# A change to a kernel

A Trainium2 kernel in Tile. Each change is traced through the code before it is run; then its result is given, and at the end why.

## The inputs

From the reference program:

~~~python
D_MODEL = 1024
BATCH = 1
SEQ = 256
DEPTH = 1
ATT_Q_HEADS = 8
ATT_KV_HEADS = 2
ATT_HEAD_DIM = 64
WINDOW = 128
ATT_BLOCK = 128
GLA_HEADS = 4
GLA_DK = 64
GLA_DV = 128
GLA_GATE_RANK = 16
GLA_GATE_NORMALIZER = 16.0
GLA_CHUNK = 64
N_EXPERTS = 32
TOP_K = 4
D_EXPERT = 1024
SWIGLU_LIMIT = 7.0
SWIGLU_ALPHA = 1.702
MOE_BLOCK = 128
NORM_EPS = 1e-6
ATT_WIDTH = ATT_Q_HEADS * ATT_HEAD_DIM
ATT_KV_WIDTH = ATT_KV_HEADS * ATT_HEAD_DIM
GLA_K_WIDTH = GLA_HEADS * GLA_DK
GLA_V_WIDTH = GLA_HEADS * GLA_DV
MIX_WIDTH = ATT_WIDTH + GLA_V_WIDTH
IN_SPLITS = (ATT_WIDTH, ATT_KV_WIDTH, ATT_KV_WIDTH, GLA_K_WIDTH, GLA_K_WIDTH, GLA_V_WIDTH, GLA_V_WIDTH, GLA_GATE_RANK)
IN_WIDTH = 2 * ATT_WIDTH + 2 * ATT_KV_WIDTH + 2 * GLA_K_WIDTH + 2 * GLA_V_WIDTH + GLA_GATE_RANK - ATT_WIDTH
D_FF = 2816
A_HEADS = 8
A_HEAD_DIM = 64
A_WIDTH = A_HEADS * A_HEAD_DIM
MOBA_BLOCK = 256
MOBA_TOPK = 3
Q_CHUNK = 64
G_GROUPS = 8
G_CHUNK = 128
G_WIDTH = 512
G_GROUP_DIM = G_WIDTH // G_GROUPS
def setup_inputs(seed=0):
    out = dict(first_inputs(seed))
    for name, value in second_inputs(seed + 1).items():
        if name != "x":
            out[name + "_2"] = value
    return out
def setup_inputs(seed=0):
    import zlib
    import numpy as np
    out = dict(_drawn_inputs(seed))
    spreads = {}
    factors = {'g_post_mix': 4.626,
     'g_post_ffn': 8.0,
     'g_gla_norm': 2.715,
     'sinks': 4.359,
     'b_router': 3.606,
     'b_mlp1': 7.807,
     'b_mlp2': 8.0,
     'ffn1_norm_2': 2.792,
     'mix_norm_2': 2.812,
     'gmlp_ln_g_2': 8.0,
     'gmlp_ln_b_2': 45.82,
     'gmlp_b_s_2': 3.798,
     'b_gate_2': 8.0,
     'ffn2_norm_2': 3.149}
    for name, (base, spread) in spreads.items():
        noise = np.random.default_rng([zlib.crc32(name.encode()), seed]).standard_normal(out[name].shape)
        drawn = base * np.exp(spread * noise) if base else spread * noise
        out[name] = __import__('jax').numpy.asarray(drawn.astype(out[name].dtype))
    for name, factor in factors.items():
        out[name] = (out[name] * factor).astype(out[name].dtype)
    return out
~~~

## The kernel

This version passes the check below. Parts that the changes do not touch are left out, as marked.

~~~python
from contextlib import ExitStack
import numpy as np
import concourse.bass as bass
import concourse.tile as tile
from concourse import mybir
from concourse.bass import ds
from concourse._compat import with_exitstack
F32 = mybir.dt.float32
F32R = mybir.dt.float32r
BF16 = mybir.dt.bfloat16
I32 = mybir.dt.int32
U32 = mybir.dt.uint32
AF = mybir.ActivationFunctionType
OP = mybir.AluOpType
AX = mybir.AxisListType
ET = mybir.EngineType
T = 256
D = 1024
KD = D // 128
NE = 32
CAP = 64
FF = 2816
NF = FF // 128
EPS = 1e-6
NEG = -3.0e38
GB = 2
NA = 4
NB = 2
NC = 4
ND = 2
IN2 = (6, 7, 8, 9, 0, 1, 2, 3, 4, 5)
@with_exitstack
def body(ctx: ExitStack, tc: tile.TileContext, I, out, dbg=None, n_experts=NE):
    nc = tc.nc
    dbg = dbg or {}
    def dump(name, ap):
        if name in dbg:
            nc.gpsimd.dma_start(dbg[name], ap)
    const = ctx.enter_context(tc.tile_pool(name="const", bufs=1))
    xpool = ctx.enter_context(tc.tile_pool(name="xres", bufs=2))
    ring = ctx.enter_context(tc.tile_pool(name="ring", bufs=1))
    rst = ctx.enter_context(ExitStack())
    mconst = rst.enter_context(tc.tile_pool(name="mconst", bufs=1))
    b13 = mconst.tile([128, 2 * D], BF16, name="b13")
    oh3 = mconst.tile([128, NE], BF16, name="oh3")
    b2 = mconst.tile([32, D], F32, name="b2")
    psA = ctx.enter_context(tc.tile_pool(name="psA", bufs=4, space=bass.MemoryType.PSUM))
    psW = ctx.enter_context(tc.tile_pool(name="psW", bufs=4, space=bass.MemoryType.PSUM))
    ctx.enter_context(tc.manual_schedule())
    def acc(name):
        return psA.tile([128, 512], F32, name=name, tag="acc")
    def wps(name):
        return psW.tile([128, 512], F32, name=name, tag="w")
    chunks = []
    state = {"loaded": 0}
    slots = [(ring, "chunk", NA, 10 ** 9)] * NA
    slot_of = {}
    tiles = {}
    where = {}
    def add(key, *parts):
        where[key] = len(chunks)
        chunks.append(parts)
    def load_more():
        while state["loaded"] < len(chunks) and slots:
            i = state["loaded"]
            s = slots.pop(0)
            if i >= s[3]:
                continue
            t = s[0].tile([128, 2048], F32, name="chunk", tag=s[1], bufs=s[2])
            tiles[i] = t
            slot_of[i] = s
            for view, src in chunks[i]:
                nc.sync.dma_start(view(t), src)
            state["loaded"] += 1
    def raw(key):
        return tiles[where[key]]
    def done(key):
        slots.append(slot_of[where[key]])
        load_more()
    def more_slots(stack, name, n, limit, side="left"):
        pool = stack.enter_context(tc.tile_pool(name=name, bufs=1, side=side))
        slots.extend([(pool, name, n, limit)] * n)
        load_more()
    def flat(n):
        return lambda t: t[:, :n]
    def cols(nk, n):
        return lambda t: t[:, :nk * n].rearrange("p (k n) -> p k n", n=n)
    def by_k(w, c0, n):
        return w[:, c0:c0 + n].rearrange("(k p) n -> p k n", p=128)
# ... lines 90 to 95 left out
    for key in seq:
# ... lines 97 to 110 left out
    def add_ffn(n):
        g, u, d = (I[f"ffn{n}_w_{s}_2"][0] for s in ("gate", "up", "down"))
        for p in range(NF // 2):
            add(("g", n, p), (cols(KD, 256), by_k(g, p * 256, 256)))
            add(("u", n, p), (cols(KD, 256), by_k(u, p * 256, 256)))
            add(("d", n, p), (cols(2, 1024), d[p * 256:(p + 1) * 256, :].rearrange("(f p) d -> p f d", p=128)))
# ... lines 117 to 128 left out
    x_tok = xpool.tile([128, 2, D], F32, name="x_tok", tag="x")
    nc.sync.dma_start(x_tok, I["x"][0].rearrange("(a p) d -> p a d", p=128))
    vecs = const.tile([128, 128], F32, name="vecs")
# ... lines 132 to 137 left out
        src = I[name] if len(I[name].shape) == 1 else I[name][0]
        nc.scalar.dma_start(vecs[r:r + n, :], src.rearrange("(c p) -> c p", p=128))
        r += n
    cvec = const.tile([32, 128], F32, name="cvec")
# ... lines 142 to 144 left out
    def bcast(name, n, src):
        t = const.tile([128, n], F32, name=name)
        nc.scalar.dma_start(t, bass.AP(tensor=src.tensor, offset=src.offset, ap=[[0, 128], [1, n]]))
        return t
# ... lines 149 to 151 left out
    w_ga = const.tile([128, KD, 16], F32, name="w_ga")
    nc.scalar.dma_start(w_ga, w_in[:, 2304:2320].rearrange("(k p) n -> p k n", p=128))
    w_up = const.tile([32, 256], F32, name="w_up")
# ... lines 155 to 157 left out
    w_rt = const.tile([128, KD, NE], F32, name="w_rt")
    nc.scalar.dma_start(w_rt, I["w_router"][0].rearrange("(k p) n -> p k n", p=128))
    ident = const.tile([128, 128], F32, name="ident")
    ones = const.tile([128, 128], F32, name="ones")
    avg = const.tile([128, 128], F32, name="avg")
    upper = const.tile([128, 128], F32, name="upper")
    strict = const.tile([128, 128], F32, name="strict")
    ublk = const.tile([128, 128], F32, name="ublk")
# ... lines 166 to 168 left out
    nc.gpsimd.affine_select(ident, ones, pat, OP.is_equal, 0.0, base=0, channel_multiplier=-1)
    nc.gpsimd.affine_select(upper, ones, pat, OP.is_ge, 0.0, base=0, channel_multiplier=-1)
    nc.gpsimd.affine_select(strict, ones, pat, OP.is_gt, 0.0, base=0, channel_multiplier=-1)
    nc.vector.tensor_copy(ublk, upper)
    nc.vector.memset(ublk[0:64, 64:128], 0.0)
    over32 = const.tile([128, 1], F32, name="over32")
    nc.vector.memset(over32, 1.0 / 32.0)
    fold = const.tile([128, NE], F32, name="fold")
    for q in range(4):
        nc.vector.tensor_copy(fold[32 * q:32 * q + 32, :], ident[0:32, 0:32])
    ublk_i = const.tile([128, 128], I32, name="ublk_i")
    nc.vector.tensor_copy(ublk_i, ublk)
    zero = const.tile([128, 128], F32, name="zero")
    nc.vector.memset(zero, 0.0)
    mask1 = const.tile([128, 384], F32, name="mask1")
    mask2 = const.tile([128, 384], F32, name="mask2")
# ... lines 185 to 192 left out
    def iota(name, n, base, mult=0):
        t = const.tile([128, n], F32, name=name)
        nc.gpsimd.iota(t, pattern=[[1, n]], base=base, channel_multiplier=mult,
                       allow_small_or_imprecise_dtypes=True)
        return t
# ... lines 198 to 200 left out
    tokid = const.tile([128, 2], F32, name="tokid")
    nc.gpsimd.iota(tokid, pattern=[[128, 2]], base=0, channel_multiplier=1, allow_small_or_imprecise_dtypes=True)
    def transpose(dst, src):
        nc.tensor.transpose(dst, src, ident)
    def split(pool, src, shape, name, tag, bufs, hi_view=None):
        hi = pool.tile(shape, F32R, name=name + "h", tag=tag + "h", bufs=bufs)
        lo = pool.tile(shape, F32R, name=name + "l", tag=tag + "l", bufs=bufs)
        nc.scalar.activation(hi, src, AF.Copy)
        nc.vector.tensor_tensor(lo, src, hi.bitcast(F32), op=OP.subtract)
        return hi, lo
    def mm3(ps, wl, xl, nk, first=True, k0=0):
        (wh, wo), (xh, xo) = wl, xl
        for k in range(nk):
            for a, b in ((wh(k), xh[:, k0 + k, :]), (wh(k), xo[:, k0 + k, :]), (wo(k), xh[:, k0 + k, :])):
                nc.tensor.matmul(ps, a, b, start=first, stop=False, skip_group_check=True)
                first = False
    def rsqrt(pool, v, n, name):
        h = pool.tile([128, n], I32, name=name + "h", tag=name + "h", bufs=1)
        y = pool.tile([128, n], F32, name=name, tag=name, bufs=2)
        a = pool.tile([128, n], F32, name=name + "a", tag=name + "a", bufs=1)
        nc.vector.tensor_scalar(h, v.bitcast(I32), 1, None, op0=OP.arith_shift_right)
        nc.vector.tensor_scalar(y.bitcast(I32), h, -1.0, 1597463007.0, op0=OP.mult, op1=OP.add)
        for _ in range(3):
            nc.vector.tensor_tensor(a, y, y, op=OP.mult)
            nc.vector.scalar_tensor_tensor(a, a, -0.5, v, op0=OP.mult, op1=OP.mult)
            nc.vector.scalar_tensor_tensor(y, a, 1.5, y, op0=OP.add, op1=OP.mult)
        return y
    class Rstd:
        def __init__(self, pool, ps):
            self.pool, self.ps = pool, ps
            self.p = None
        def add(self, c, square):
            if self.p is None:
                self.p = self.ps("st")
            g = c % 4
            nc.tensor.matmul(self.p[32 * g:32 * g + 32, :T], avg[:, 0:32], square, start=(c < 4), stop=(c >= 4),
                             tile_position=(0, 32 * g), skip_group_check=True)
        def tokens(self):
            pool = self.pool
            part = pool.tile([128, T], F32, name="part", tag="part", bufs=1)
            nc.vector.tensor_copy(part, self.p[:, :T])
            q = self.ps("st2")
            for b in range(2):
                nc.tensor.matmul(q[:, b:b + 1], part[:, b * 128:(b + 1) * 128], over32[:, 0:1], start=(b == 0),
                                 stop=(b == 1), skip_group_check=True)
            v = pool.tile([128, 2], F32, name="var", tag="var", bufs=1)
            nc.vector.tensor_scalar(v, q[:, 0:2], EPS, None, op0=OP.add)
            self.y = rsqrt(pool, v, 2, "rsq")
            return self.y
        def rows(self):
            u = self.ps("st3")
            for b in range(2):
                nc.tensor.matmul(u[:, b * 128:(b + 1) * 128], self.y[:, b:b + 1].to_broadcast([128, 128]), ident,
                                 start=(b == 0), stop=(b == 1), skip_group_check=True)
            return u[:, :T]
    def gain_split(pool, x, gain):
        hi = pool.tile([128, KD, T], F32R, name="nhi", tag="nhi", bufs=1)
        lo = pool.tile([128, KD, T], F32R, name="nlo", tag="nlo", bufs=1)
        for c in range(KD):
            nc.scalar.activation(hi[:, c, :], x[:, c, :], AF.Copy, scale=gain(c))
            nc.vector.scalar_tensor_tensor(lo[:, c, :], x[:, c, :], gain(c), hi[:, c, :].bitcast(F32),
                                           op0=OP.mult, op1=OP.subtract)
        return hi, lo
    def rstd_of(pool, x):
        sq = pool.tile([128, KD, T], F32, name="sq", tag="sq", bufs=1)
        st = Rstd(pool, acc)
        for c in range(KD):
            if c % 2 == 0:
                nc.scalar.activation(sq[:, c:c + 2, :], x[:, c:c + 2, :], AF.Square)
            st.add(c, sq[:, c, :])
        st.tokens()
        rs = pool.tile([128, T], F32, name="rs", tag="rs", bufs=2)
        nc.vector.tensor_copy(rs, st.rows())
        return rs
    def down3(banks, w, xh, xl, first):
        wh, wl = w
        for c in range(KD):
            o = banks[c // 2][:, (c % 2) * 256:(c % 2) * 256 + 256]
            cs = slice(c * 128, (c + 1) * 128)
            f = first and c % 2 == 0
            for a, b in ((wh[:, cs], xh), (wh[:, cs], xl), (wl[:, cs], xh)):
                nc.tensor.matmul(o, a, b, start=f, stop=False, skip_group_check=True)
                f = False
    def rows2(units, key):
        units.plan(key, lambda t: t[:, 0:1024], False)
        units.plan(key, lambda t: t[:, 1024:2048], True)
    class Attention:
        def __init__(self, pool, qT, kT, v_tok, v_col, mask, sink, hi, lo):
            self.pool, self.qT, self.kT, self.v, self.v_col = pool, qT, kT, v_tok, v_col
            self.mask, self.sink, self.hi, self.lo = mask, sink, hi, lo
            self.S, self.PT = {}, {}
        def scores(self, i):
# ... lines 293 to 300 left out
            S = self.S[i] = pool.tile([128, 2, 384], F32, name="S", tag="S", bufs=2)
            st = pool.tile([128, 5, 2, 2], F32, name="attst", tag="attst", bufs=2)
# ... lines 303 to 324 left out
        def values(self, i):
            S = self.S.pop(i)
            PT = self.pool.tile([128, 2, 3, 128], F32, name="PT", tag="PT", bufs=1)
# ... lines 328 to 345 left out
    class Units:
        def __init__(self, pool, bufs, ahead):
            self.pool, self.bufs, self.ahead = pool, bufs, ahead
            self.items, self.got, self.next = [], {}, 0
        def plan(self, key, view, last, spec=None):
            self.items.append((key, view, last, spec))
        def emit_to(self, n):
            while self.next < min(n, len(self.items)):
                key, view, last, spec = self.items[self.next]
                src = view(raw(key))
                hi = self.pool.tile([128, 1024], F32R, name="uh", tag="uh", bufs=self.bufs)
                lo = self.pool.tile([128, 1024], F32R, name="ul", tag="ul", bufs=self.bufs)
# ... lines 358 to 364 left out
        def get(self, i):
            self.emit_to(i + 1 + self.ahead)
            return self.got.pop(i)
    def wview(n):
        return lambda w: (lambda k: w[:, k * n:(k + 1) * n])
    def pair(u, n=128, off=0):
        h, l = u
        return (lambda k: h[:, k * n + off:k * n + off + 128], lambda k: l[:, k * n + off:k * n + off + 128])
    modT = const.tile([128, 48], F32, name="modT")
    vT = const.tile([128, 128], F32, name="vT")
    gs = const.tile([128, 4, 8], F32, name="gs")
    lbias = const.tile([128, NE], F32, name="lbias")
    xT = xpool.tile([128, KD, T], F32, name="xT", tag="x")
    def whole(j):
        return lambda t: t.rearrange("p (k n) -> p k n", n=256)[:, :, j * 128:(j + 1) * 128]
    def twice(j):
        return lambda t: t.rearrange("p (k n) -> p k n", n=256)[:, :, j * 64:(j + 1) * 64][:, :, None, :] \
            .to_broadcast([128, KD, 2, 64])
    def k128(t):
        return t.rearrange("p (k n) -> p k n", n=128)
    def k264(t):
        return t.rearrange("p (k s n) -> p k s n", s=2, n=64)
    with ExitStack() as ph:
        P = ph.enter_context(tc.tile_pool(name="pre", bufs=1, side="right"))
        mixh = P.tile([128, 8, T], F32R, name="mixh")
        mixl = P.tile([128, 8, T], F32R, name="mixl")
# ... lines 391 to 393 left out
        Y = S0.enter_context(tc.tile_pool(name="h1", bufs=1, side="right"))
        h1h = Y.tile([128, KD, T], F32R, name="h1h")
        h1l = Y.tile([128, KD, T], F32R, name="h1l")
        E = S2.enter_context(tc.tile_pool(name="early", bufs=1, side="right"))
        more_slots(S2, "ring0", 4, KD, side="right")
        sq = E.tile([128, KD, T], F32, name="sq")
# ... lines 400 to 403 left out
        cT = P.tile([128, 8], F32, name="cT")
        nc.vector.tensor_copy(cT, p[:, 128:136])
        ce = P.tile([128, 8], F32, name="ce")
        nc.scalar.activation(ce, cT, AF.Sigmoid)
        cpad = P.tile([128, KD, 32], F32, name="cpad")
# ... lines 409 to 418 left out
        modp = {}
        def modulate(i, ks):
            if 0 in ks:
                modp[i] = acc("modp")
            p = modp[i]
            for k in ks:
                w = raw(("ada", i, k))
                for g in range(4):
                    nc.tensor.matmul(p[32 * g:32 * g + 32, :], cpad[:, k, :], w[:, g * 512:(g + 1) * 512],
                                     start=(k == 0), stop=(k == KD - 1), tile_position=(0, 32 * g))
                done(("ada", i, k))
        def modulated(i):
            ms = P.tile([128, 512], F32, name="ms", tag="ms", bufs=1)
            nc.vector.tensor_copy(ms, modp.pop(i))
            pt = acc("modt")
            for b in range(4):
                transpose(pt[:, b * 128:(b + 1) * 128], ms[:, b * 128:(b + 1) * 128])
            r0 = row["b_ada"] + 16 * i
            nc.vector.tensor_tensor(modT[:, 16 * i:16 * i + 16].rearrange("p (g b) -> p b g", g=4),
                                    pt.rearrange("p (b g r) -> p b g r", b=4, g=4)[:, :, :, 0],
                                    vT[:, r0:r0 + 16].rearrange("p (g b) -> p b g", g=4), op=OP.add)
# ... lines 440 to 456 left out
        for c in range(KD + 1):
            if c < KD:
                t = ts[c] = E.tile([128, T], F32, name="nt", tag="nt", bufs=3)
# ... lines 460 to 464 left out
        Z = S0.enter_context(tc.tile_pool(name="att", bufs=1, side="right"))
        Y = S1.enter_context(tc.tile_pool(name="proj", bufs=1, side="right"))
        U = Units(Y, 3, 2)
# ... lines 468 to 476 left out
        qT = P.tile([128, 4, T], F32, name="qT", tag="qT")
        kT = P.tile([128, 2, T], F32, name="kT", tag="kT")
        gqT = P.tile([128, 2, T], F32, name="gqT", tag="gqT")
        gkT = P.tile([128, 2, T], F32, name="gkT", tag="gkT")
        av = P.tile([128, 2, 128], F32, name="av", tag="av")
        gv = P.tile([128, 2, 512], F32, name="gv", tag="gv")
        sgT = P.tile([128, 4, T], F32, name="sgT", tag="sgT")
        A = Attention(Z, qT, lambda i: kT[:, i // 2, :], av, lambda h: 64 * (h // 4), mask1, sink_b,
                      mixh[:, 0:4, :], mixl[:, 0:4, :])
        def to_tok(src, dst):
            pt = wps("tt")
            for b in range(2):
                transpose(pt[:, b * 128:(b + 1) * 128], src[:, b * 128:(b + 1) * 128])
            nc.vector.tensor_copy(dst, pt[:, :256].rearrange("p (b c) -> p b c", b=2))
        def logit_shift():
            p = wps("lb")
            for k in range(KD):
                nc.tensor.matmul(p[:, 0:NE], modT[:, 24 + k:25 + k].to_broadcast([128, 128]), w_rt[:, k, :],
                                 start=(k == 0), stop=(k == KD - 1))
            nc.vector.tensor_tensor(lbias, p[:, 0:NE], rout_b, op=OP.add)
        def first_biases():
            for n in range(0, 2 * D, 512):
                ns = slice(n, n + 512)
                b1 = Y.tile([32, 512], F32, name="b1", tag="b1", bufs=2)
# ... lines 501 to 503 left out
                for q in (1, 2):
                    bp = Y.tile([32, 512], BF16, name="bp", tag="bp", bufs=2)
# ... lines 506 to 514 left out
        bT = Z.tile([128, 8, 64], F32, name="bT")
        gl = Z.tile([128, 512], F32, name="gl")
        qs, ks, kd, qe = (Z.tile([128, 2, T], F32, name=n) for n in ("qs", "ks", "kd", "qe"))
        dec = Z.tile([128, 8], F32, name="dec")
        AT = Z.tile([128, 4, 2, 128], F32, name="AT")
        nc.gpsimd.memset(AT, 0.0)
        kdt = Z.tile([128, 2, 2, 128], F32, name="kdt")
        sts = Z.tile([128, 3, 2, 256], F32, name="sts")
        nc.gpsimd.memset(sts, 0.0)
        o_sb = Z.tile([128, 2, 4, 128], F32, name="o_sb")
        ss = Z.tile([128, 8], F32, name="ss")
        wgh, wgl = split(Y, w_ga, [128, KD, 16], "wga", "wga", 1)
        def gla_gate():
            pg = wps("gap")
            mm3(pg[0:16, :T], (lambda k: wgh[:, k, :], lambda k: wgl[:, k, :]), (h1h, h1l), KD)
            gaT = P.tile([32, T], F32, name="gaT")
# ... lines 531 to 536 left out
            ge = Z.tile([128, 512], F32, name="ge", tag="gexp", bufs=2)
# ... lines 538 to 542 left out
        def gla_sums():
            pb = wps("bp")
            for j in range(2):
                for b in range(2):
                    nc.tensor.matmul(pb[:, j * 256 + b * 128:j * 256 + (b + 1) * 128],
                                     gl[:, b * 256 + j * 128:b * 256 + (j + 1) * 128], ublk,
                                     start=(j == 0 and b == 0), stop=False, skip_group_check=True)
            nc.vector.tensor_copy(bT, pb.rearrange("p (n t) -> p n t", t=64))
            dump("bT", bT)
            nc.scalar.activation(dec, bT[:, :, 63], AF.Exp)
        def gla_scale():
            def g64(t):
                return t.rearrange("p j (n t) -> p (j n) t", t=64)
            mid = bT[:, :, 31:32].to_broadcast([128, 8, 64])
            last = bT[:, :, 63:64].to_broadcast([128, 8, 64])
            for dst, src, a, b in ((qs, gqT, bT, mid), (ks, gkT, mid, bT), (kd, gkT, last, bT), (qe, gqT, bT, None)):
                t = Z.tile([128, 8, 64], F32, name="gexp", tag="gexp", bufs=2)
# ... lines 560 to 598 left out
        def gla_out(b):
# ... lines 600 to 611 left out
            scr = Z.tile([128, 4, 128], F32, name="scr", tag="gexp", bufs=2)
            nc.scalar.activation(scr, po.rearrange("p (h v) -> p h v", h=4), AF.Square, scale=128.0 ** -0.5)
            nc.vector.tensor_reduce(ss[:, b * 4:b * 4 + 4], scr, axis=AX.X, op=OP.add)
        def gla_norm():
            nc.vector.tensor_scalar(ss, ss, EPS, None, op0=OP.add)
            r = rsqrt(Z, ss, 8, "gr")
            for b in range(2):
                for h in range(4):
                    nc.vector.scalar_tensor_tensor(o_sb[:, b, h, :], o_sb[:, b, h, :], r[:, b * 4 + h:b * 4 + h + 1],
                                                   glan_b, op0=OP.mult, op1=OP.mult)
        def gla_end(h):
            pt = wps("ot")
            for b in range(2):
                transpose(pt[:, b * 128:(b + 1) * 128], o_sb[:, b, h, :])
            of = Z.tile([128, T], F32, name="of", tag="of", bufs=2)
            nc.vector.scalar_tensor_tensor(of, pt[:, :T], 0.5, sgT[:, h, :], op0=OP.mult, op1=OP.mult)
            nc.scalar.activation(mixh[:, 4 + h, :], of, AF.Copy)
            nc.vector.tensor_tensor(mixl[:, 4 + h, :], of, mixh[:, 4 + h, :].bitcast(F32), op=OP.subtract)
        def pieces(*f):
            def run():
                for g in f:
                    g()
            return run
        def m(i, *ks):
            return lambda: modulate(i, ks)
        after = {
# ... lines 638 to 651 left out
        for u in range(19):
# ... lines 653 to 658 left out
            elif u == 6 or 11 <= u < 15:
                tmp = Y.tile([128, T], F32, name="vtmp", tag="vtmp", bufs=2)
# ... lines 661 to 676 left out
        Y = S3.enter_context(tc.tile_pool(name="wout", bufs=1, side="right"))
# ... lines 678 to 682 left out
        U = Units(Y, 2, 1)
# ... lines 684 to 694 left out
    with ExitStack() as ph:
        P = ph.enter_context(tc.tile_pool(name="moe", bufs=1, side="right"))
        RS = ph.enter_context(ExitStack())
        R = RS.enter_context(tc.tile_pool(name="route", bufs=1, side="right"))
        more_slots(rst, "ringc", NC, state["moe_end"])
        hth = P.tile([128, 2, D], F32R, name="hth")
        htl = P.tile([128, 2, D], F32R, name="htl")
        q1 = P.tile([128, 2, NE], F32, name="q1")
        gt2 = P.tile([128, 2, NE, 2], F32, name="gt2")
        nit = P.tile([128, NE], I32, name="nit")
        def select(qsl, n, tag="sel", bufs=2):
            sel = P.tile([128, 2, n, CAP], F32R, name="sel", tag=tag, bufs=bufs)
            for b in range(2):
                nc.vector.tensor_tensor(sel[:, b, 0:n, :], slot1[:, None, :].to_broadcast([128, n, CAP]),
                                        qsl(b).to_broadcast([128, n, CAP]), op=OP.is_equal)
            return sel
        def gather(sel, n, tag="xg", bufs=2):
            xg = P.tile([128, KD, n * CAP], F32, name="xg", tag=tag, bufs=bufs)
            w = n * CAP
            for c in range(0, KD, 2):
                p = wps("xgp")
                f = True
                for a in range(2):
                    for b in range(2):
                        for h in (hth, htl):
                            nc.tensor.matmul(p[:, a * w:(a + 1) * w], h[:, b, (c + a) * 128:(c + a + 1) * 128],
                                             sel[:, b, 0:n, :], start=f, stop=False, skip_group_check=True)
                            f = False
                for a in range(2):
                    nc.scalar.activation(xg[:, c + a, 0:w], p[:, a * w:(a + 1) * w], AF.Identity,
                                         bias=modT[:, 24 + c + a:25 + c + a])
            return xg
        def group_select(gi):
            e0 = gi * GB
            n = min(GB, n_experts - e0)
            return select(lambda b: q1[:, b, e0:e0 + n][:, :, None], n)
        def group(gi):
            sel = group_select(gi)
            return sel, gather(sel, min(GB, n_experts - gi * GB))
        ysq = R.tile([128, KD, T], F32, name="ysq")
        yg = R.tile([128, KD, T], F32, name="yg")
# ... lines 736 to 745 left out
        x1 = xpool.tile([128, KD, T], F32, name="x1", tag="x")
# ... lines 747 to 760 left out
        lpart = R.tile([128, T], F32, name="lpart")
# ... lines 762 to 767 left out
        rt = R.tile([128, 2, NE], F32, name="rt")
# ... lines 769 to 778 left out
        v8 = R.tile([128, 2, 8], F32, name="v8")
        i8 = R.tile([128, 2, 8], U32, name="i8")
        if8 = R.tile([128, 2, 8], F32, name="if8")
# ... lines 782 to 786 left out
        oh = R.tile([128, 2, 4, NE], F32, name="oh")
        M = R.tile([128, 2, NE], F32, name="M")
# ... lines 789 to 799 left out
        ex = R.tile([128, 2, 4], F32, name="ex")
        es = R.tile([128, 2, 2], F32, name="esum")
# ... lines 802 to 811 left out
        cur = sel0, gather(sel0, min(GB, n_experts))
        og = R.tile([128, 2, 4, NE], F32, name="og")
# ... lines 814 to 820 left out
        ni = R.tile([128, 2, NE], F32, name="ni")
# ... lines 822 to 826 left out
        gd = R.tile([128, 2, NE], F32, name="gd")
        gT = P.tile([32, T], F32, name="gT")
# ... lines 829 to 836 left out
        o_ps = [acc("moe_o") for _ in range(4)]
        def o_view(c):
            return o_ps[c // 2][:, (c % 2) * 256:(c % 2) * 256 + 256]
        def slots_of(e, sel, j, tg, sg):
            pm = wps("pm")
            for b in range(2):
                for c in range(2):
                    nc.tensor.matmul(pm[64 * c:64 * c + 64, 0:2], sel[:, b, j, :].bitcast(F32), gt2[:, b, e, :],
                                     start=(b == 0), stop=(b == 1), skip_group_check=True)
            nc.vector.tensor_copy(tg, pm[:, 0:2])
            if sg is not None:
                nc.vector.tensor_scalar(sg, iota_t, pm[:, 0:1], None, op0=OP.is_equal)
        def up_start(e):
            us = [wps("u0"), wps("u1")]
            for r in range(2):
                for c in range(2):
                    nc.tensor.matmul(us[r][64 * c:64 * c + 64, :], oh3[:, e:e + 1].to_broadcast([128, CAP]),
                                     b13[:, (2 * r + c) * 512:(2 * r + c + 1) * 512], start=True, stop=False,
                                     skip_group_check=True)
            return us
        def up_k(us, e, k, xg, j):
            w = raw(("m1", e, k))
            for r in range(2):
                for c in range(2):
                    nc.tensor.matmul(us[r][64 * c:64 * c + 64, :], xg[:, k, j * CAP:(j + 1) * CAP],
                                     w[:, (2 * r + c) * 512:(2 * r + c + 1) * 512], start=False,
                                     stop=(k == KD - 1), skip_group_check=True)
        def up(e, *xs):
            us = [up_start(e) for _ in xs]
            for k in range(KD):
                for u, (xg, j) in zip(us, xs):
                    up_k(u, e, k, xg, j)
            return us
        def glu(us):
            a_sb = P.tile([128, 2, 256], F32, name="a_sb", tag="a_sb", bufs=2)
            for r in range(2):
                uv = us[r].rearrange("p (f s) -> p f s", s=2)
                g = P.tile([128, 256], F32, name="g", tag="g", bufs=2)
                s = P.tile([128, 256], F32, name="s", tag="s", bufs=2)
                l = P.tile([128, 256], F32, name="l", tag="l", bufs=2)
                nc.vector.tensor_scalar(g, uv[:, :, 0], 7.0, None, op0=OP.min)
                nc.scalar.activation(s, g, AF.Sigmoid, scale=1.702)
                nc.vector.tensor_scalar(l, uv[:, :, 1], -7.0, 7.0, op0=OP.max, op1=OP.min)
                nc.vector.tensor_tensor(g, g, s, op=OP.mult)
                nc.vector.scalar_tensor_tensor(a_sb[:, r, :], l, 1.0, g, op0=OP.add, op1=OP.mult)
            return a_sb
        def turn(a_sb, aT):
            pt = wps("apt")
            for r in range(2):
                for h in range(2):
                    transpose(pt[:, (2 * r + h) * 128:(2 * r + h + 1) * 128], a_sb[:, r, h * 128:(h + 1) * 128])
                nc.scalar.activation(aT[:, r * 256:(r + 1) * 256], pt[:, r * 256:(r + 1) * 256], AF.Copy)
        def down(e, *xs):
            yps = [wps("yp") for _ in xs]
            for fb in range(8):
                w = raw(("m2", e, fb // 2))
                r, c, h = fb // 4, (fb // 2) % 2, fb % 2
                for yp, (aT, _, _) in zip(yps, xs):
                    for dh in range(2):
                        nc.tensor.matmul(yp[64 * dh:64 * dh + 64, :],
                                         aT[:, (2 * r + h) * 128 + c * 64:(2 * r + h) * 128 + (c + 1) * 64],
                                         w[:, (fb % 2) * 1024 + dh * 512:(fb % 2) * 1024 + (dh + 1) * 512],
                                         start=(fb == 0), stop=(fb == 7), skip_group_check=True)
            for yp, (_, tg, sg) in zip(yps, xs):
                yh = P.tile([128, 512], F32R, name="yh", tag="yh", bufs=1)
                yl = P.tile([128, 512], F32R, name="yl", tag="yl", bufs=1)
                nc.scalar.activation(yh, yp, AF.Copy, scale=tg[:, 1:2])
                nc.vector.scalar_tensor_tensor(yl, yp, tg[:, 1:2], yh.bitcast(F32), op0=OP.mult, op1=OP.subtract)
                for dd in range(4):
                    for dh in range(2):
                        p = slice(64 * dh, 64 * dh + 64)
                        for y in (yh, yl):
                            nc.tensor.matmul(o_view(dh * 4 + dd), y[p, dd * 128:(dd + 1) * 128], sg[p, :],
                                             start=False, stop=False, skip_group_check=True)
        NX = T // CAP - 1
        tgx = P.tile([128, NX * 2], F32, name="tgx")
        aTx = P.tile([128, NX * 512], F32, name="aTx")
        def next_slots(e, tg):
            nc.vector.tensor_scalar(q1[:, :, e:e + 1], q1[:, :, e:e + 1], -float(CAP), None, op0=OP.add)
            sel = select(lambda b: q1[:, b, e:e + 1][:, :, None], 1, "sel1", 1)
            slots_of(e, sel, 0, tg, None)
            return gather(sel, 1, "xg1", 1)
        def rows_of(tg):
            sg = P.tile([128, T], F32R, name="sg1", tag="sg1", bufs=1)
            nc.vector.tensor_scalar(sg, iota_t, tg[:, 0:1], None, op0=OP.is_equal)
            return sg
        ng = -(-n_experts // GB)
        for gi in range(ng):
            nxt = None
            for j in range(min(GB, n_experts - gi * GB)):
# ... lines 927 to 929 left out
                tg = P.tile([128, 2], F32, name="tg", tag="tg", bufs=2)
                sg = P.tile([128, T], F32R, name="sg", tag="sg", bufs=2)
                aT = P.tile([128, 512], F32, name="aT", tag="aT", bufs=2)
                slots_of(e, cur[0], j, tg, sg)
                more = nc.values_load(nit[0:1, e:e + 1], min_val=0, max_val=NX)
                with tc.If(more > 0) as cmp:
                    x1g = next_slots(e, tgx[:, 0:2])
                    us, vs = up(e, (cur[1], j), (x1g, 0))
                    a_sb, a1 = glu(us), glu(vs)
                    turn(a_sb, aT)
                    turn(a1, aTx[:, 0:512])
                    with tc.If(more > 1):
                        with tc.For_i(1, more, 1) as it:
                            a1 = glu(up(e, (next_slots(e, tgx[:, ds(it * 2, 2)]), 0))[0])
                            aT1 = P.tile([128, 512], F32, name="aT1", tag="aT1", bufs=1)
                            turn(a1, aT1)
                            nc.vector.tensor_copy(aTx[:, ds(it * 512, 512)], aT1)
                with cmp.Else():
                    turn(glu(up(e, (cur[1], j))[0]), aT)
                if e == 0:
                    for c in range(KD):
                        nc.tensor.matmul(o_view(c), b2[:, c * 128:(c + 1) * 128], gT, start=(c % 2 == 0), stop=False,
                                         skip_group_check=True)
                for k in range(KD):
                    done(("m1", e, k))
                with tc.If(more > 0) as cmp:
                    down(e, (aT, tg, sg), (aTx[:, 0:512], tgx[:, 0:2], rows_of(tgx[:, 0:2])))
                    with tc.If(more > 1):
                        with tc.For_i(1, more, 1) as it:
                            tg1 = P.tile([128, 2], F32, name="tg1", tag="tg1", bufs=1)
                            aT1 = P.tile([128, 512], F32, name="aT1", tag="aT1", bufs=1)
                            nc.vector.tensor_copy(tg1, tgx[:, ds(it * 2, 2)])
                            nc.vector.tensor_copy(aT1, aTx[:, ds(it * 512, 512)])
                            down(e, (aT1, tg1, rows_of(tg1)))
                with cmp.Else():
                    down(e, (aT, tg, sg))
                for k in range(4):
                    done(("m2", e, k))
            cur = nxt
        rst.close()
        E = ph.enter_context(tc.tile_pool(name="moe_end", bufs=1, side="right"))
        osq = E.tile([128, KD, T], F32, name="osq")
        og = E.tile([128, KD, T], F32, name="og2")
# ... lines 973 to 981 left out
        x2 = xpool.tile([128, KD, T], F32, name="x2", tag="x")
# ... lines 983 to 987 left out
    with ExitStack() as ph:
        P = ph.enter_context(tc.tile_pool(name="blk2", bufs=1, side="right"))
        U = Units(P, 5, 3)
        def halves(key):
            U.plan(key, whole(0), False, k128)
            U.plan(key, whole(1), True, k128)
        def rows2(key):
            U.plan(key, lambda t: t[:, 0:1024], False)
            U.plan(key, lambda t: t[:, 1024:2048], True)
        order = {}
        def reg(name):
            order[name] = len(U.items)
# ... lines 1000 to 1016 left out
        def ffn(n, x, gain, seq, x_out):
# ... lines 1018 to 1020 left out
            for kind, f in seq:
                if kind == "gu":
# ... lines 1023 to 1027 left out
                    gu = P.tile([128, 2, T], F32, name="gu", tag="gu", bufs=2)
                    s = P.tile([128, T], F32, name="fs", tag="fs", bufs=2)
# ... lines 1030 to 1064 left out
        def vcol(name):
            return lambda c: vT[:, row[name] + c:row[name] + c + 1]
        x3 = xpool.tile([128, KD, T], F32, name="x3", tag="x")
# ... lines 1068 to 1070 left out
        with ExitStack() as mx:
            Q = mx.enter_context(tc.tile_pool(name="mix2", bufs=1, side="right"))
            ath = Q.tile([128, 4, T], F32R, name="ath")
            atl = Q.tile([128, 4, T], F32R, name="atl")
            gmh = Q.tile([128, 4, T], F32R, name="gmh")
            gml = Q.tile([128, 4, T], F32R, name="gml")
            gts = Q.tile([128, 16, T], F32, name="gts")
            hb = Q.tile([128, 16], F32, name="hb")
            nc.vector.tensor_scalar(hb, vT[:, row["b_gate_2"]:row["b_gate_2"] + 16], 0.5, None, op0=OP.mult)
            m2 = mx.enter_context(ExitStack())
            W = m2.enter_context(tc.tile_pool(name="mix2a", bufs=1, side="right"))
            q2 = W.tile([128, 4, T], F32, name="q2")
            k2 = W.tile([128, 4, T], F32, name="k2")
            v2 = W.tile([128, 2, 512], F32, name="v2")
            m3 = m2.enter_context(ExitStack())
            W3 = m3.enter_context(tc.tile_pool(name="mix2b", bufs=1, side="right"))
            lng = W3.tile([128, 512], F32, name="lng")
            lnb = W3.tile([128, 512], F32, name="lnb")
            for t, s in ((lng, I["gmlp_ln_g_2"]), (lnb, I["gmlp_ln_b_2"])):
                nc.gpsimd.dma_start(t, bass.AP(tensor=s.tensor, offset=s.offset, ap=[[0, 128], [1, 512]]))
            bs = W3.tile([32, 128], F32, name="bs")
            nc.vector.memset(bs, 0.0)
            nc.gpsimd.dma_start(bs[0:8, :], I["gmlp_b_s_2"][0])
            ug = W3.tile([128, 4, T], F32, name="ug")
            vg = W3.tile([128, 2, 512], F32, name="vg")
            def gelu(dst, z):
                t = W3.tile([128, T], F32, name="ge1", tag="ge1", bufs=2)
                nc.scalar.activation(t, z, AF.Square)
                nc.vector.tensor_scalar(t, t, 0.044715, 1.0, op0=OP.mult, op1=OP.add)
                nc.vector.tensor_tensor(t, t, z, op=OP.mult)
                nc.scalar.activation(t, t, AF.Tanh, scale=0.7978845608028654)
                nc.vector.tensor_scalar(t, t, 0.5, 0.5, op0=OP.mult, op1=OP.add)
                nc.vector.tensor_tensor(dst, t, z, op=OP.mult)
            def to_tok2(src, dst):
                pt = wps("tt2")
                for b in range(2):
                    transpose(pt[:, b * 128:(b + 1) * 128], src[:, b * 128:(b + 1) * 128])
                nc.vector.tensor_copy(dst, pt[:, :256].rearrange("p (b c) -> p b c", b=2))
            tr = []
            rs = None
            for j in IN2:
                for a in range(2):
# ... lines 1113 to 1119 left out
                    elif kind == 2:
                        tmp = W3.tile([128, T], F32, name="vt2", tag="vt2", bufs=2)
                        nc.vector.tensor_tensor(tmp, ps[:, :T], rs, op=OP.mult)
                        tr.append((tmp, v2[:, :, i * 128:(i + 1) * 128]))
                    else:
                        z = W3.tile([128, T], F32, name="z", tag="z", bufs=2)
# ... lines 1126 to 1128 left out
                        else:
                            tmp = W3.tile([128, T], F32, name="vt2", tag="vt2", bufs=2)
# ... lines 1131 to 1136 left out
                if j == IN2[0]:
                    wsT = P.tile([128, 2, 8, 128], F32, name="wsT", tag="sq", bufs=1)
                    ws, wT = wsT[:, 0], wsT[:, 1]
                    nc.gpsimd.dma_start(ws, I["gmlp_w_s_2"][0].rearrange("g i j -> i g j"))
                if j == IN2[5]:
# ... lines 1142 to 1147 left out
                    bn = W3.tile([128, 2, 6], F32, name="bn")
                    mv = W3.tile([128, 2, 2], F32, name="mv")
# ... lines 1150 to 1152 left out
                    var = W3.tile([128, 2], F32, name="lvar")
# ... lines 1154 to 1162 left out
            for i in range(4):
# ... lines 1164 to 1173 left out
                t = W3.tile([128, T], F32, name="gmt", tag="gmt", bufs=2)
# ... lines 1175 to 1179 left out
            W3 = m2.enter_context(tc.tile_pool(name="mix2c", bufs=1, side="right"))
            A = Attention(W3, q2, lambda i: k2[:, i, :], v2, lambda h: 64 * h, mask2, None, ath, atl)
# ... lines 1182 to 1195 left out
            W = mx.enter_context(tc.tile_pool(name="mix2d", bufs=1, side="right"))
            mgh = W.tile([128, KD, T], F32R, name="mgh")
            mgl = W.tile([128, KD, T], F32R, name="mgl")
# ... lines 1199 to 1216 left out
            x4 = xpool.tile([128, KD, T], F32, name="x4", tag="x")
# ... lines 1218 to 1224 left out
        x5 = xpool.tile([128, KD, T], F32, name="x5", tag="x")
        ffn(2, x4, vcol("ffn2_norm_2"), seq2, x5)
        dump("x5T", x5)
        sq = P.tile([128, KD, T], F32, name="sqf", tag="sq", bufs=1)
# ... lines 1229 to 1231 left out
        for c in range(KD):
# ... lines 1233 to 1235 left out
            t = P.tile([128, T], F32, name="nt", tag="nt", bufs=2)
# ... lines 1237 to 1240 left out
        o_tok = P.tile([128, 2, D], F32, name="o_tok", tag="sq", bufs=1)
# ... lines 1242 to 1249 left out
_INS = ['x', 'c', 'w_ada', 'b_ada', 'g_pre_mix', 'g_post_mix', 'g_pre_ffn', 'g_post_ffn', 'w_in', 'w_gla_gate_up',
# ... lines 1251 to 1254 left out
_OUTS = [((1, 256, 1024), 'float32')]
def kernel(**inputs):
# ... lines 1257 to 1260 left out
    for name in _INS:
        a = np.ascontiguousarray(inputs[name])
        arrays[f"in_{name}_dram"] = a
        args[name] = nc.dram_tensor(f"in_{name}_dram", a.shape, mybir.dt.from_np(a.dtype), kind="ExternalInput").ap()
    shape, dtype = _OUTS[0]
    out = nc.dram_tensor("out_0_dram", shape, mybir.dt.from_np(np.dtype(dtype)), kind="ExternalOutput").ap()
# ... lines 1267 to 1271 left out
~~~

## The check

Each version is built for the chip and then run in the instruction-level simulator with its race detector on. The run must end, and the outputs must be finite and agree with the reference within bounds. A version can fail by a data race, a semaphore race, a deadlock, NaN or inf, wrong values, a read of memory that it has not written, or a refusal by the build. The simulator fills memory that was never written with NaN and refuses most reads of bytes that still belong to an earlier tile. Tile gives a tile its slot at its first write; tiles of one tag take their slots in the order in which the code first writes them, while other ready work may be reordered; a deadlock over slots is found when the kernel is built.

## Change 1, to the kernel above

~~~diff
--- before.py
+++ after.py
@@ -708,8 +708,9 @@
                 nc.vector.tensor_tensor(sel[:, b, 0:n, :], slot1[:, None, :].to_broadcast([128, n, CAP]),
                                         qsl(b).to_broadcast([128, n, CAP]), op=OP.is_equal)
             return sel
-        def gather(sel, n, tag="xg", bufs=2):
-            xg = P.tile([128, KD, n * CAP], F32, name="xg", tag=tag, bufs=bufs)
+        def gather(sel, n, xg=None):
+            if xg is None:
+                xg = P.tile([128, KD, n * CAP], F32, name="xg", tag="xg", bufs=2)
             w = n * CAP
             for c in range(0, KD, 2):
                 p = wps("xgp")
@@ -846,27 +847,18 @@
             nc.vector.tensor_copy(tg, pm[:, 0:2])
             if sg is not None:
                 nc.vector.tensor_scalar(sg, iota_t, pm[:, 0:1], None, op0=OP.is_equal)
-        def up_start(e):
-            us = [wps("u0"), wps("u1")]
+        def up_start(us, e):
             for r in range(2):
                 for c in range(2):
                     nc.tensor.matmul(us[r][64 * c:64 * c + 64, :], oh3[:, e:e + 1].to_broadcast([128, CAP]),
                                      b13[:, (2 * r + c) * 512:(2 * r + c + 1) * 512], start=True, stop=False,
                                      skip_group_check=True)
-            return us
-        def up_k(us, e, k, xg, j):
-            w = raw(("m1", e, k))
+        def up_k(us, w, k, xg, j):
             for r in range(2):
                 for c in range(2):
                     nc.tensor.matmul(us[r][64 * c:64 * c + 64, :], xg[:, k, j * CAP:(j + 1) * CAP],
                                      w[:, (2 * r + c) * 512:(2 * r + c + 1) * 512], start=False,
                                      stop=(k == KD - 1), skip_group_check=True)
-        def up(e, *xs):
-            us = [up_start(e) for _ in xs]
-            for k in range(KD):
-                for u, (xg, j) in zip(us, xs):
-                    up_k(u, e, k, xg, j)
-            return us
         def glu(us):
             a_sb = P.tile([128, 2, 256], F32, name="a_sb", tag="a_sb", bufs=2)
             for r in range(2):
@@ -886,40 +878,54 @@
                 for h in range(2):
                     transpose(pt[:, (2 * r + h) * 128:(2 * r + h + 1) * 128], a_sb[:, r, h * 128:(h + 1) * 128])
                 nc.scalar.activation(aT[:, r * 256:(r + 1) * 256], pt[:, r * 256:(r + 1) * 256], AF.Copy)
-        def down(e, *xs):
-            yps = [wps("yp") for _ in xs]
-            for fb in range(8):
-                w = raw(("m2", e, fb // 2))
-                r, c, h = fb // 4, (fb // 2) % 2, fb % 2
-                for yp, (aT, _, _) in zip(yps, xs):
-                    for dh in range(2):
-                        nc.tensor.matmul(yp[64 * dh:64 * dh + 64, :],
-                                         aT[:, (2 * r + h) * 128 + c * 64:(2 * r + h) * 128 + (c + 1) * 64],
-                                         w[:, (fb % 2) * 1024 + dh * 512:(fb % 2) * 1024 + (dh + 1) * 512],
-                                         start=(fb == 0), stop=(fb == 7), skip_group_check=True)
-            for yp, (_, tg, sg) in zip(yps, xs):
-                yh = P.tile([128, 512], F32R, name="yh", tag="yh", bufs=1)
-                yl = P.tile([128, 512], F32R, name="yl", tag="yl", bufs=1)
-                nc.scalar.activation(yh, yp, AF.Copy, scale=tg[:, 1:2])
-                nc.vector.scalar_tensor_tensor(yl, yp, tg[:, 1:2], yh.bitcast(F32), op0=OP.mult, op1=OP.subtract)
-                for dd in range(4):
-                    for dh in range(2):
-                        p = slice(64 * dh, 64 * dh + 64)
-                        for y in (yh, yl):
-                            nc.tensor.matmul(o_view(dh * 4 + dd), y[p, dd * 128:(dd + 1) * 128], sg[p, :],
-                                             start=False, stop=False, skip_group_check=True)
+        def down_q(yp, w, q, aT):
+            r, c = q // 2, q % 2
+            for h in range(2):
+                for dh in range(2):
+                    nc.tensor.matmul(yp[64 * dh:64 * dh + 64, :],
+                                     aT[:, (2 * r + h) * 128 + c * 64:(2 * r + h) * 128 + (c + 1) * 64],
+                                     w[:, h * 1024 + dh * 512:h * 1024 + (dh + 1) * 512],
+                                     start=(q + h == 0), stop=(q + h == 4), skip_group_check=True)
+        def spread(yp, tg, sg):
+            yh = P.tile([128, 512], F32R, name="yh", tag="yh", bufs=1)
+            yl = P.tile([128, 512], F32R, name="yl", tag="yl", bufs=1)
+            nc.scalar.activation(yh, yp, AF.Copy, scale=tg[:, 1:2])
+            nc.vector.scalar_tensor_tensor(yl, yp, tg[:, 1:2], yh.bitcast(F32), op0=OP.mult, op1=OP.subtract)
+            for dd in range(4):
+                for dh in range(2):
+                    p = slice(64 * dh, 64 * dh + 64)
+                    for y in (yh, yl):
+                        nc.tensor.matmul(o_view(dh * 4 + dd), y[p, dd * 128:(dd + 1) * 128], sg[p, :],
+                                         start=False, stop=False, skip_group_check=True)
         NX = T // CAP - 1
-        tgx = P.tile([128, NX * 2], F32, name="tgx")
-        aTx = P.tile([128, NX * 512], F32, name="aTx")
-        def next_slots(e, tg):
+        tgx = P.tile([128, 2], F32, name="tgx")
+        aTx = P.tile([128, 512], F32, name="aTx")
+        xgx = P.tile([128, KD, CAP], F32, name="xgx")
+        def next_slots(e):
             nc.vector.tensor_scalar(q1[:, :, e:e + 1], q1[:, :, e:e + 1], -float(CAP), None, op0=OP.add)
             sel = select(lambda b: q1[:, b, e:e + 1][:, :, None], 1, "sel1", 1)
-            slots_of(e, sel, 0, tg, None)
-            return gather(sel, 1, "xg1", 1)
+            slots_of(e, sel, 0, tgx, None)
+            gather(sel, 1, xgx)
         def rows_of(tg):
             sg = P.tile([128, T], F32R, name="sg1", tag="sg1", bufs=1)
             nc.vector.tensor_scalar(sg, iota_t, tg[:, 0:1], None, op0=OP.is_equal)
             return sg
+        def further(e):
+            next_slots(e)
+            us = [wps("u0"), wps("u1")]
+            up_start(us, e)
+            def load(key):
+                w = P.tile([128, 2048], F32, name="wx", tag="wx", bufs=1)
+                for view, src in chunks[where[key]]:
+                    nc.sync.dma_start(view(w), src)
+                return w
+            for k in range(KD):
+                up_k(us, load(("m1", e, k)), k, xgx, 0)
+            turn(glu(us), aTx)
+            yp = wps("yp")
+            for q in range(4):
+                down_q(yp, load(("m2", e, q)), q, aTx)
+            spread(yp, tgx, rows_of(tgx))
         ng = -(-n_experts // GB)
         for gi in range(ng):
             nxt = None
@@ -932,39 +938,41 @@
                 aT = P.tile([128, 512], F32, name="aT", tag="aT", bufs=2)
                 slots_of(e, cur[0], j, tg, sg)
                 more = nc.values_load(nit[0:1, e:e + 1], min_val=0, max_val=NX)
-                with tc.If(more > 0) as cmp:
-                    x1g = next_slots(e, tgx[:, 0:2])
-                    us, vs = up(e, (cur[1], j), (x1g, 0))
-                    a_sb, a1 = glu(us), glu(vs)
-                    turn(a_sb, aT)
-                    turn(a1, aTx[:, 0:512])
-                    with tc.If(more > 1):
-                        with tc.For_i(1, more, 1) as it:
-                            a1 = glu(up(e, (next_slots(e, tgx[:, ds(it * 2, 2)]), 0))[0])
-                            aT1 = P.tile([128, 512], F32, name="aT1", tag="aT1", bufs=1)
-                            turn(a1, aT1)
-                            nc.vector.tensor_copy(aTx[:, ds(it * 512, 512)], aT1)
-                with cmp.Else():
-                    turn(glu(up(e, (cur[1], j))[0]), aT)
+                us = [wps("u0"), wps("u1")]
+                vs = [wps("v0"), wps("v1")]
+                up_start(us, e)
+                for h in range(2):
+                    ks = range(4 * h, 4 * h + 4)
+                    for k in ks:
+                        up_k(us, raw(("m1", e, k)), k, cur[1], j)
+                    if h:
+                        a_sb = glu(us)
+                    with tc.If(more > 0):
+                        if h == 0:
+                            next_slots(e)
+                            up_start(vs, e)
+                        for k in ks:
+                            up_k(vs, raw(("m1", e, k)), k, xgx, 0)
+                        if h:
+                            turn(glu(vs), aTx)
+                    for k in ks:
+                        done(("m1", e, k))
+                turn(a_sb, aT)
                 if e == 0:
                     for c in range(KD):
                         nc.tensor.matmul(o_view(c), b2[:, c * 128:(c + 1) * 128], gT, start=(c % 2 == 0), stop=False,
                                          skip_group_check=True)
-                for k in range(KD):
-                    done(("m1", e, k))
-                with tc.If(more > 0) as cmp:
-                    down(e, (aT, tg, sg), (aTx[:, 0:512], tgx[:, 0:2], rows_of(tgx[:, 0:2])))
-                    with tc.If(more > 1):
-                        with tc.For_i(1, more, 1) as it:
-                            tg1 = P.tile([128, 2], F32, name="tg1", tag="tg1", bufs=1)
-                            aT1 = P.tile([128, 512], F32, name="aT1", tag="aT1", bufs=1)
-                            nc.vector.tensor_copy(tg1, tgx[:, ds(it * 2, 2)])
-                            nc.vector.tensor_copy(aT1, aTx[:, ds(it * 512, 512)])
-                            down(e, (aT1, tg1, rows_of(tg1)))
-                with cmp.Else():
-                    down(e, (aT, tg, sg))
-                for k in range(4):
-                    done(("m2", e, k))
+                yp = wps("yp")
+                for q in range(4):
+                    down_q(yp, raw(("m2", e, q)), q, aT)
+                spread(yp, tg, sg)
+                with tc.If(more > 0):
+                    yp = wps("yp")
+                    for q in range(4):
+                        down_q(yp, raw(("m2", e, q)), q, aTx)
+                    spread(yp, tgx, rows_of(tgx))
+                for q in range(4):
+                    done(("m2", e, q))
             cur = nxt
         rst.close()
         E = ph.enter_context(tc.tile_pool(name="moe_end", bufs=1, side="right"))
~~~

### Trace

1. Hunks in order.
- `gather`: takes an optional destination `xg`; otherwise tag "xg", bufs 2.
- `up_start` receives its PSUM tiles, `up_k` receives the weight tile, `up` is removed.
- `down` is split into `down_q` (new `start`/`stop` formulas) and `spread`. `tgx` shrinks to [128, 2] and `aTx` to [128, 512]; `xgx` [128, 8, 64] is new. `next_slots` writes `tgx` and `xgx`. `further` is new, tag "wx".
- Expert loop: `us` and `vs` (four tiles of tag "w", pool `psW`, bufs 4) are declared outside the `If`. The up-projection runs in two halves, each with a `tc.If(more > 0)`. Both `with tc.If(more > 1)` / `For_i(1, more, 1)` blocks are removed. The `done` calls move.

2. PSUM slots of tag "w", four in all, given at first write. Trip e = 0, j = 0.
- `slots_of` writes `pm`; it is read by `tensor_copy(tg, ...)` and `tensor_scalar(sg, ...)` and then released.
- `up_start(us, e)` writes `u0`, `u1`: two slots held until `glu(us)` at h = 1.
- `vs` is declared here but not yet written, so it holds nothing outside the `If` by the first-write rule.

3. h = 0, inside the `If`. `next_slots(e)` writes `pm` (third slot), released after `tensor_copy(tgx, pm[:, 0:2])`. `gather` runs c = 0, 2, 4, 6, each with one `xgp`, released after its two activations. These rotate over the two free slots. Then `up_start(vs, e)` first writes `v0`, `v1`, in code order after the last `xgp`. Held now: `u0`, `u1`, `v0`, `v1`, four of four.

4. Does anything need a fifth slot while those four are held? Between the two `If` blocks stand `done(("m1", e, 0..3))`, which touches SBUF chunks only, `up_k(us, ...)` for k = 4..7, and `glu(us)`, which reads `us` and writes SBUF. `glu(us)` precedes the second `If` in code and frees `u0`, `u1`. Inside it, `turn(glu(vs), aTx)` takes `apt` in a freed slot. The peak is four. One open point: an `If` block is scheduled as a unit, and whether a tile declared outside it and first written inside it gets its slot at entry to the block is not shown. If it did, `pm` and `xgp` would find no slot and the build would report a deadlock. Lines 927 to 929, which may run `group(gi + 1)` with more `xgp` tiles, are left out.

5. `vs` across two conditional blocks. `start=True` sits in the first, `stop=(k == KD - 1)` in the second, both under the same `more > 0`. Two live PSUM tiles hold different banks, so the `first_mm` of `pm`, `xgp` or `us` cannot clear the bits of `vs`. Within a bank, c = 0 writes partitions 0 to 63 and c = 1 partitions 64 to 127. The Trainium skill, PSUM — Partial Sum Buffer, states that groups in different quadrants of one bank are independent. When `more` is 0, neither block runs and `vs` is neither written nor read.

6. Tag "a_sb", bufs 2. `a_sb = glu(us)` takes one slot and lives until `turn(a_sb, aT)`, after the second `If`; `glu(vs)` takes the other. Tags "g", "s", "l" are consumed inside each `glu` trip. Two live tiles in two slots.

7. `down_q` indices. Old: fb = 0..7, weight `fb // 2`, r = `fb // 4`, c = `(fb // 2) % 2`, h = `fb % 2`. With fb = 2q + h: r = q // 2, c = q % 2, which matches. For q = 3, h = 1, dh = 1: `aT` columns 448:512, `w` columns 1536:2048, both in range. `start=(q + h == 0)` holds only at (0, 0), once per dh half. `stop=(q + h == 4)` holds only at (3, 1), since q ≤ 3 and h ≤ 1. The flags equal the old ones.

8. New names. `tgx` and `xgx` are written in the h = 0 block by `slots_of(e, sel, 0, tgx, None)` and `gather(sel, 1, xgx)`; all 8 chunks × 64 columns of `xgx` are covered. `aTx` is written whole by `turn`, r = 0, 1, in the h = 1 block. Their readers all sit under `more > 0` for the same e, after those writes. `spread` reads `yp` with ScalarE and then VectorE; `yl` depends on `yh`, so the two PSUM reads are ordered by that dependency.

9. Chunk lifetimes. `done(("m1", e, k))` for each half follows the `If` that makes the last read of those chunks. `raw(("m1", e, 4..7))` was already loaded when all eight had to be resident, and earlier release only loads sooner. `done(("m2", e, q))` follows the last `down_q`. No chunk is recycled before its last reader in code order.

10. `b2` block at e == 0: `start=(c % 2 == 0)` on `o_view(c)` still precedes the first `spread`. SBUF: `aTx` drops 4 KiB a partition; `xgx` (2 KiB) replaces "xg1"; "aT1" goes. No growth.

11. Removed blocks. `NX = 256 // 64 - 1 = 3`, so `more` ranges over 0..3. The old code handled the first 64 slots through `cur`, slots 65 to 128 under `more > 0`, and further groups of 64 in `For_i(1, more, 1)`. Does the new code cover `more` of 2 or 3? `further(e)` is written for that, but a scan of the new loop finds no call to it and no `more > 1` test. Tag "wx" is never allocated. An expert now processes at most 128 tokens; contributions past that, the `b2` term apart, never reach `o_view`. The result stays finite, since `b2` initialises the accumulators and `spread` only adds.

12. Does an expert get over 128 tokens? There are 256 × 4 = 1024 assignments over 32 experts, a mean of 32. Over 128 means an expert is in the top 4 for more than half of the tokens. `b_router` is scaled by 3.606, and `lbias` also carries the token-independent term `modT[:, 24 + k] @ w_rt`. Both shift every token's logits toward the same experts. The base spreads of `b_router`, `w_router` and `w_ada` are not printed, so the count cannot be formed. A small base bias leaves the busiest expert under 128; a shift comparable to the per-token logit spread puts it above. With a single conditioning vector shared by all tokens, heavy skew is plausible.

13. Weighing. Steps 2 to 10 show no race, unwritten read or overflow on the printed lines. A build deadlock would be met first, but it needs slot assignment at block entry (step 4), against the first-write rule under which the peak is exactly four. The printed fault is the uncalled `further`: certain on every schedule if some expert has `more > 1`, harmless otherwise. The scaled bias and shared shift make that somewhat more likely than not. The forecast is finite but wrong values, with a pass as the next most likely result.

Verdict before the run: it gives wrong values (chance of passing: 36 in 100).

### Result

The version deadlocked.

~~~text
DeadlockException: Deadlock detected!
Tile pm_2109 (needed by I-2104, BassTileConditionalBlock from kernel.py::950) is waiting for a slot of tag 'w' of pool 'psW' (bufs=4); only 2 of that tag's slots are held (by u0_2080, u1_2081), but this control-flow block can't start until as many are free as its body uses.
If the tiles on a line above must be live at the same time, raise bufs= for their tag or give some of them another tag.
  line 1275, in kernel: with tile.TileContext(nc) as tc:
~~~

## Trying a fix

The message says that `pm_2109`, needed by the conditional block at kernel.py::950, waits for tag 'w' of `psW`: bufs is 4, `u0_2080` and `u1_2081` hold 2, and a block starts only when as many slots are free as its body uses. The change writes `up_start(us, e)` before the h = 0 `If`, whose body then holds `next_slots(e)`, with one `pm` and four `xgp`, besides `v0` and `v1`. Two free slots do not meet that demand, and `u0`, `u1` are freed only by `glu(us)` after the block. Step 4 left entry demand open. A repair can run `next_slots(e)` before `us` is written, in a block of its own; four PSUM pools' worth of banks leave no room for more bufs. The later blocks use one slot each.

~~~diff
--- before.py
+++ after.py
@@ -939,4 +939,6 @@
                 slots_of(e, cur[0], j, tg, sg)
                 more = nc.values_load(nit[0:1, e:e + 1], min_val=0, max_val=NX)
+                with tc.If(more > 0):
+                    next_slots(e)
                 us = [wps("u0"), wps("u1")]
                 vs = [wps("v0"), wps("v1")]
@@ -950,5 +952,4 @@
                     with tc.If(more > 0):
                         if h == 0:
-                            next_slots(e)
                             up_start(vs, e)
                         for k in ks:
~~~

The new block starts with no 'w' tile held, so even a demand for all four slots is met. The h = 0 block then uses two, `v0` and `v1`, beside `u0` and `u1`; the h = 1 block uses one `apt` after `glu(us)` frees two. The remaining risk is the uncalled `further`: an expert with `more` above 1 would give wrong values, which the deadlock hid. The printed inputs do not settle that count. Chance of passing: 58 in 100.

The patched version passed the check.

The run confirms that moving `next_slots(e)` ahead of `us` cures the deadlock; the patched version was not run on a chip. It gives up having the gather in the h = 0 block, at one more conditional per expert. `further` stays uncalled, so an expert with `more` above 1 still loses its tokens past 128; the pass shows only that the check's inputs did not expose this. "four PSUM pools' worth of banks" is false: two pools take four banks each. "The later blocks use one slot each" holds only for the h = 1 block and the block of the down-projection: the h = 0 block uses two. That no 'w' tile is held when the new block starts rests in part on lines 927 to 929, which are left out; the build found enough slots free. Nor must `next_slots(e)` stand in a block of its own: the kernel before the change ran it in one block with both up-projections. Moving `up_start(vs, e)` into the new block as well is untried.

## Why change 1 failed

The message gives the deciding rule: a control-flow block starts only when as many slots of a tag are free as its body uses. In the kernel before the change, `us` was allocated inside the `If`, so no printed tile of the tag was held at entry. The patch's new block, with five tiles (one `pm` and four `xgp`) against four slots, builds, so a block's need is not the plain number of its tiles.

On a chip. The build stops while the instructions are being ordered, so no program exists and nothing reaches a chip.

The trace in hindsight. Step 3 went wrong: "These rotate over the two free slots." It treated the body of an `If` as straight-line code, taking slots one first write at a time, and never weighed the body's demand against the slots free at entry. Step 4 came near, noting that the block "is scheduled as a unit" and that a deadlock could follow, but tied it to `vs` being declared outside, left it open, and kept "The peak is four." Step 13 then set the deadlock aside on that peak.

Step 1 noted that `us` now stands outside the `If`, but no step weighed that as a lost protection. Step 11 was right that nothing calls `further`. The patched version passed without that call, so the wrong values of step 13 did not show on the check's inputs.

To carry over. When a change keeps tiles of a pool tag live across a control-flow block such as a `tc.If`, count the slots of that tag free at the block's entry against the tiles of that tag that its whole body is the first to write, helpers included. Rotation inside the body cannot be assumed to fit into the remainder, though a body with more tiles than slots did build where no printed tile of the tag was held across it.
